# A change to a kernel

A Trainium2 kernel in raw Bass. Each change is traced through the code before it is run; then its result is given, and at the end why.

## The inputs

From the reference program:

~~~python
D_MODEL = 1024
BATCH = 1
SEQ = 1024
DEPTH = 1
ATT_HEADS = 8
ATT_HEAD_DIM = 64
ATT_WIDTH = ATT_HEADS * ATT_HEAD_DIM
Q_BLOCK = 128
CONV_WIDTH = 512
CONV_TAPS = 31
SC_WIDTH = 512
SC_TAPS = 3
N_BRANCH = 3
_IN_SIZES = (ATT_WIDTH, ATT_WIDTH, ATT_WIDTH, ATT_HEADS,
             CONV_WIDTH, CONV_WIDTH, SC_WIDTH, SC_WIDTH, SC_WIDTH)
IN_COLS = sum(_IN_SIZES)
IN_SPLITS = [sum(_IN_SIZES[:i + 1]) for i in range(len(_IN_SIZES) - 1)]
N_EXPERTS = 32
N_GROUPS = 8
EXPERTS_PER_GROUP = N_EXPERTS // N_GROUPS
TOP_K = 2
EXPERT_FF = 512
DISPATCH_BLOCK = 256
DEEPNORM_ALPHA = (2 * DEPTH) ** 0.25
DEEPNORM_BETA = (8 * DEPTH) ** -0.25
LN_EPS = 1e-5
kernel_name = "fox_conformer_shortconv_grouped_moe_deepnorm"
_drawn_inputs = setup_inputs
def setup_inputs(seed: int = 0) -> dict:
    key = jax.random.key(seed)
    ks = jax.random.split(key, 24)
    f32 = jnp.float32
    L, D = DEPTH, D_MODEL
    nrm = lambda k, shape: jax.random.normal(k, shape, f32)
    x = nrm(ks[0], (BATCH, SEQ, D))
    w_in = nrm(ks[1], (L, D, IN_COLS)) * D ** -0.5
    b_forget = 3.0 + 0.1 * nrm(ks[2], (L, ATT_HEADS))
    conv_w = nrm(ks[3], (L, CONV_TAPS, CONV_WIDTH)) * CONV_TAPS ** -0.5
    conv_b = 0.02 * nrm(ks[4], (L, CONV_WIDTH))
    conv_ln_g = 1.0 + 0.02 * nrm(ks[5], (L, CONV_WIDTH))
    conv_ln_b = 0.02 * nrm(ks[6], (L, CONV_WIDTH))
    sc_w = nrm(ks[7], (L, SC_TAPS, SC_WIDTH)) * SC_TAPS ** -0.5
    w_branch = nrm(ks[8], (L, N_BRANCH, ATT_WIDTH, D)) * (ATT_WIDTH ** -0.5 * DEEPNORM_BETA)
    w_gate = nrm(ks[9], (L, N_BRANCH, D, D)) * D ** -0.5
    b_gate = 0.02 * nrm(ks[10], (L, N_BRANCH, D))
    w_out = nrm(ks[11], (L, D, D)) * (D ** -0.5 * DEEPNORM_BETA)
    ln1_g = 1.0 + 0.02 * nrm(ks[12], (L, D))
    ln1_b = 0.02 * nrm(ks[13], (L, D))
    w_up = nrm(ks[14], (L, N_EXPERTS, D, 2 * EXPERT_FF)) * D ** -0.5
    w_down = nrm(ks[15], (L, N_EXPERTS, EXPERT_FF, D)) * (EXPERT_FF ** -0.5 * DEEPNORM_BETA)
    ln2_g = 1.0 + 0.02 * nrm(ks[16], (L, D))
    ln2_b = 0.02 * nrm(ks[17], (L, D))
    w_router = nrm(ks[18], (D, N_EXPERTS)) * D ** -0.5
    b_router = 0.01 * nrm(ks[19], (N_EXPERTS,))
    return {"x": x, "w_in": w_in, "b_forget": b_forget, "conv_w": conv_w,
            "conv_b": conv_b, "conv_ln_g": conv_ln_g, "conv_ln_b": conv_ln_b,
            "sc_w": sc_w, "w_branch": w_branch, "w_gate": w_gate, "b_gate": b_gate,
            "w_out": w_out, "ln1_g": ln1_g, "ln1_b": ln1_b, "w_up": w_up,
            "w_down": w_down, "ln2_g": ln2_g, "ln2_b": ln2_b,
            "w_router": w_router, "b_router": b_router}
def setup_inputs(seed=0):
    import zlib
    import numpy as np
    out = dict(_drawn_inputs(seed))
    spreads = {}
    factors = {'b_forget': 34.808,
     'conv_b': 3.859,
     'conv_ln_g': 4.329,
     'conv_ln_b': 7.729,
     'b_gate': 5.446,
     'ln2_g': 8.203,
     'ln2_b': 8.23}
    for name, (base, spread) in spreads.items():
        noise = np.random.default_rng([zlib.crc32(name.encode()), seed]).standard_normal(out[name].shape)
        drawn = base * np.exp(spread * noise) if base else spread * noise
        out[name] = __import__('jax').numpy.asarray(drawn.astype(out[name].dtype))
    for name, factor in factors.items():
        out[name] = (out[name] * factor).astype(out[name].dtype)
    return out
~~~

## The kernel

This version passes the check below. Parts that the changes do not touch are left out, as marked.

~~~python
import numpy as np
import concourse.bass as bass
from concourse import mybir
from contextlib import ExitStack
FP32 = mybir.dt.float32
FP32R = mybir.dt.float32r
BF16 = mybir.dt.bfloat16
I32 = mybir.dt.int32
ALU = mybir.AluOpType
ACT = mybir.ActivationFunctionType
AX = mybir.AxisListType
P = 128
SEQ = 1024
D = 1024
KT = D // P
TT = SEQ // P
HALF = 512
HEADS, DH = 8, 64
W = 512
CT = W // P
CTAPS, STAPS = 31, 3
NBR = 3
# ... lines 23 to 25 left out
KC = 4
RING = 4
RING5 = 3
ROW_CONVW = 0
ROW_SCW = CTAPS
ROW_CONVB = ROW_SCW + STAPS
ROW_LNG = ROW_CONVB + 1
ROW_LNB = ROW_LNG + 1
ROW_BGATE = ROW_LNB + 1
ROWS = ROW_BGATE + NBR * D // W
NE, NG, EPG, TOPK = 32, 8, 4, 2
FF = 512
NBLK = NE + (SEQ * TOPK) // P
NB1 = NBLK + 1
NO_TOK, NO_ROW = 4 * SEQ, 8 * SEQ
UPT, DNT = D // P, FF // P
XT = UPT + DNT
RRAW, RSPL = 12, 6
ALPHA = 2.0 ** 0.25
EPS = 1e-5
MASKED = -1e30
KB = 1024
PASSES = 3
CONV_LINKS = CTAPS + STAPS
LN_D = 5
KINDS = ("g", "a", "c", "h", "b", "q", "k", "v")
COL = dict(g=G0, a=A0, c=C0, h=H0, b=B0, q=Q0, k=K0, v=V0)
NCH = 2 * len(KINDS)
RAW2 = 16 * CT * NCH // RING
def program(nc, x, w_in, b_forget, conv_w, conv_b, conv_ln_g, conv_ln_b, sc_w,
# ... lines 56 to 59 left out
    def at(name, shape, dtype, kb):
        return nc.alloc_sbuf_tensor_at(name, shape, dtype, offset=base + int(kb * KB))
    def sem(name):
        return ctx.enter_context(nc.semaphore(name))
    with ctx:
        ctx.enter_context(nc.sbuf_tensor("whole_map", [P, 207 * KB // 4], FP32))
# ... lines 66 to 95 left out
        stat = at("stat", [P, 2, 16], FP32, 206.125)
        eps = at("eps", [P, 1], FP32, 206.0625)
# ... lines 98 to 100 left out
        AUG = DH + 2
# ... lines 102 to 122 left out
        x1 = at("x1", [P, D], FP32, 128)
# ... lines 124 to 135 left out
        biota = at("biota", [P, NB1], FP32, 68.75)
        ones_e = at("ones_e", [P, NE], FP32, 69)
        tokm = at("tokm", [P, TT], FP32, 69.125)
        rowm = at("rowm", [P, TOPK, TT], FP32, 69.25)
        iota_p = at("iota_p", [P, P], FP32, 69.5)
        prb = at("prb", [P, TT, NE], FP32, 112)
        p2 = at("p2", [P, TT, NE], FP32, 113)
# ... lines 143 to 154 left out
        gates = at("gates", [P, TOPK, TT], FP32, 125.5)
# ... lines 156 to 159 left out
        bmap = at("bmap", [P, NBLK, NE], FP32, 127)
        by_rank = at("by_rank", [P, TOPK, TT, P], FP32, 48)
        by_blk = at("by_blk", [P, TOPK, TT, NB1], FP32, 56)
        vals = at("vals", [P, TOPK, TT, 3, NB1], FP32, 133)
        expert_i = at("expert_i", [P, NBLK], I32, 203)
        last_i = at("last_i", [P, 1], I32, 203.1875)
        tail_i = at("tail_i", [P, 1], I32, 203.9375)
        tok_tab = at("tok_tab", [P, NB1], I32, 203.21875)
        row_tab = at("row_tab", [P, NB1], I32, 203.4375)
        gate_tab = at("gate_tab", [P, NB1], FP32, 203.65625)
        tok_i = at("tok_i", [P, 1], I32, 203.875)
        row_i = at("row_i", [P, 1], I32, 203.90625)
# ... lines 172 to 178 left out
        ye = at("ye", [P, D], FP32, 76)
        e_first = at("e_first", [P, UPT, D], FP32, 80)
        sil = at("sil", [P, FF], FP32, 112)
        hid = at("hid", [P, FF], FP32, 114)
        e_raw = at("e_raw", [P, RRAW, D], FP32, 144)
        comb = at("comb", [P, TT, D], FP32, 80)
        zout = at("zout", [P, 2, D], FP32, 116)
        lng2 = at("lng2", [P, D], FP32, 124)
        lnb2 = at("lnb2", [P, D], FP32, 128)
        ps = ctx.enter_context(nc.psum_tensor("ps", [P, 8, HALF], FP32))
        forget_d = nc.dram_tensor("forget_d", [HEADS, 2, 2, SEQ], FP32, kind="Internal").ap()
        conv_d = nc.dram_tensor("conv_d", [W, SEQ], FP32, kind="Internal").ap()
        sc_d = nc.dram_tensor("sc_d", [W, SEQ], FP32, kind="Internal").ap()
        x1_d = nc.dram_tensor("x1_d", [SEQ, D], FP32, kind="Internal").ap()
        y_d = nc.dram_tensor("y_d", [TOPK * SEQ, D], FP32, kind="Internal").ap()
        rows_in, wf_in, forget_out = sem("rows_in"), sem("wf_in"), sem("forget_out")
        consts, pads, xt_t, xt_h, xt_l = sem("consts"), sem("pads"), sem("xt_t"), sem("xt_h"), sem("xt_l")
        cols_t, cols_ok, wf_h, wf_l, f_mm, f_act, f_dve = (sem(n) for n in (
# ... lines 197 to 215 left out
        ms_h, ms_l, y_mm, y1_ok, ln6, x1_ok, x1_out = (sem(n) for n in (
            "ms_h", "ms_l", "y_mm", "y1_ok", "ln6", "x1_ok", "x1_out"))
        rt_t1, rt_c, rt_m, rt_lc, rt_mm, lg_ok = (sem(n) for n in ("rt_t1", "rt_c", "rt_m", "rt_lc", "rt_mm", "lg_ok"))
        r_const, r_chain, r_exp, r_sel, r_cnt, r_vals, r_tab, r_done = (sem(n) for n in (
            "r_const", "r_chain", "r_exp", "r_sel", "r_cnt", "r_vals", "r_tab", "r_done"))
        eraw_in = [sem(f"eraw_in{i}") for i in range(RRAW)]
        e_h, e_used = sem("e_h"), sem("e_used")
        e_all = sem("e_all")
        e_l = sem("e_l")
        first_in = [sem(f"first_in{s}") for s in range(UPT)]
        xg_zero, tok_ok, row_ok, xg_in = sem("xg_zero"), sem("tok_ok"), sem("row_ok"), sem("xg_in")
        tx_ok, xe_h, xe_l, sil_ok, hid_ok = sem("tx_ok"), sem("xe_h"), sem("xe_l"), sem("sil_ok"), sem("hid_ok")
        th_ok, ht_h, ht_l, ye_ok, ye_out = sem("th_ok"), sem("ht_h"), sem("ht_l"), sem("ye_ok"), sem("ye_out")
        par9_in, comb_in, comb_s = sem("par9_in"), sem("comb_in"), sem("comb_s")
        add1 = [sem(f"add1_{t}") for t in range(4)]
        add2 = [sem(f"add2_{t}") for t in range(TT)]
        ln9, out_ok, out_dma = sem("ln9"), sem("out_ok"), [sem("out_dma0"), sem("out_dma1")]
        std3, std6, std9 = sem("std3"), sem("std6"), sem("std9")
        passed_sp, passed_pool, passed_dve, passed_pe = (sem(n) for n in ("passed_sp", "passed_pool", "passed_dve", "passed_pe"))
        block = ctx.enter_context(nc.Block())
        def flat(b, n=2):
            return ps[:, b:b + n, :].rearrange("p a b -> p (a b)")
        def tiles(b, n=2):
            return ps[:, b:b + n, :].rearrange("p a (k n) -> p (a k) n", n=P)
        def bank3(t):
            return (4, 5, 0, 1, 2, 3, 6, 7)[t]
        def nkeys(r):
            return 2 * (r // 2) + 2
        @block.sync
        def _(sp):
# ... lines 246 to 306 left out
            sp.dma_start(lng1[:], ln1_g[0].partition_broadcast(P)).then_inc(par6_in, 16)
            sp.dma_start(lnb1[:], ln1_b[0].partition_broadcast(P)).then_inc(par6_in, 16)
            def load(n, s0, src):
                sp.wait_ge(e_l, n + 1)
                sp.dma_start(e_raw[:, s0, :], src).then_inc(eraw_in[s0], 16)
            sp.dma_start(x_res[:], x[0, 0:P, :]).then_inc(xres_in, 16)
            for s in range(XT):
                load(s, s, w_up[0, 1, s * P:(s + 1) * P, :] if s < UPT else w_down[0, 0, (s - UPT) * P:(s - UPT + 1) * P, :])
            sp.wait_ge(x1_ok, 1)
            sp.dma_start(x1_d[0:P, :], x1[:]).then_inc(x1_out, 16)
            with nc.sync.Fori(1, TT) as t:
                sp.wait_ge(y1_ok, t + 1)
                sp.dma_start(x_res[:], x[0, bass.ds(t * P, P), :]).then_inc(xres_in, 16)
                sp.wait_ge(x1_ok, t + 1)
                sp.dma_start(x1_d[bass.ds(t * P, P), :], x1[:]).then_inc(x1_out, 16)
            sp.wait_ge(ms_l, 2 * TT)
            for s in range(UPT):
# ... lines 324 to 326 left out
            def load_step(b, n0):
                up_e = nc.sync.value_load(expert_i[0:1, bass.ds(b, 1)], min_val=0, max_val=NE - 1)
                dn_e = nc.sync.value_load(expert_i[0:1, bass.ds(b - 1, 1)], min_val=0, max_val=NE - 1)
                for s in range(XT):
                    if s < UPT:
                        src = w_up[0, bass.ds(up_e, 1), s * P:(s + 1) * P, :]
                    else:
                        src = w_down[0, bass.ds(dn_e, 1), (s - UPT) * P:(s - UPT + 1) * P, :]
                    load(n0 + s, s, src.rearrange("a p n -> (a p) n"))
            load_step(2, XT)
            sp.dma_start(lng2[:], ln2_g[0].partition_broadcast(P)).then_inc(par9_in, 16)
            sp.dma_start(lnb2[:], ln2_b[0].partition_broadcast(P)).then_inc(par9_in, 16)
            sp.wait_ge(x1_out, 16 * TT)
            sp.dma_start(comb[:], x1_d.rearrange("(t p) n -> p t n", p=P)).then_inc(comb_in, 16)
            with nc.sync.Fori(3, last_b + 1) as b:
                load_step(b, (b - 1) * XT)
            last_e = nc.sync.value_load(expert_i[0:1, bass.ds(last_b, 1)], min_val=0, max_val=NE - 1)
            for s in range(DNT):
                src = w_down[0, bass.ds(last_e, 1), s * P:(s + 1) * P, :]
                load(last_b * XT + s, s, src.rearrange("a p n -> (a p) n"))
            for t in range(TT):
                sp.wait_ge(out_ok, t + 1)
                sp.dma_start(out[0, t * P:(t + 1) * P, :], zout[:, t % 2, :]).then_inc(out_dma[t % 2], 16)
            for u in range(2):
                sp.wait_ge(out_dma[u], 16 * TT // 2)
        @block.gpsimd
        def _(pool):
            pool.sem_inc(qk_l, 1)
            nc.gpsimd.memset(ident[:], 0.0).then_inc(consts, 1)
            nc.gpsimd.memset(mask_b[:, 0:P], 0.0).then_inc(consts, 1)
            nc.gpsimd.memset(mask_b[:, P:2 * P], MASKED).then_inc(consts, 1)
            pool.wait_ge(consts, 3)
            nc.gpsimd.affine_select(out=ident[:], in_=ident[:], compare_op=ALU.not_equal, fill=1.0,
# ... lines 360 to 370 left out
            with nc.gpsimd.Fori(0, HEADS // 2) as i:
                for u in range(2):
                    pool.wait_ge(qk_h, 2 * i + u + 1)
                    nc.gpsimd.tensor_tensor(qk_lo[:, u], qk_raw[:], qk_hi[:, u], ALU.subtract).then_inc(qk_l, 1)
            pool.wait_ge(merge_ok, NBR * KT + 1)
            pool.wait_ge(wo_l, KT)
            def steps(dst, pattern, base, channel_multiplier):
                nc.gpsimd.iota(dst, pattern, base=base, channel_multiplier=channel_multiplier,
                               allow_small_or_imprecise_dtypes=True).then_inc(r_const, 1)
            steps(kneg[:], [[0, TT], [0, NG], [-1, EPG]], EPG, 0)
            steps(gneg[:], [[0, TT], [-1, NG]], NG, 0)
            steps(thr[:], [[0, NE], [P, TT - 1]], P, 0)
            steps(biota[:], [[1, NB1]], 0, 0)
            steps(iota_p[:], [[1, P]], 0, 0)
            steps(tokm[:], [[P, TT]], -NO_TOK, 1)
            steps(rowm[:], [[SEQ, TOPK], [P, TT]], -NO_ROW, 1)
            nc.gpsimd.memset(one_b[:], 1.0).then_inc(r_const, 1)
            nc.gpsimd.memset(ones_e[:], 1.0).then_inc(r_const, 1)
            pool.wait_ge(r_const, 9)
            nc.gpsimd.affine_select(out=tri_b[:], in_=one_b[:], compare_op=ALU.is_ge, fill=0.0,
                                    base=-1, pattern=[[1, P]], channel_multiplier=-1).then_inc(r_const, 1)
            def gather(b):
                if not isinstance(b, int) or b > 0:
                    pool.wait_ge(xg_in, 16 * b)
                    pool.sem_inc(passed_pool, 1)
                nc.gpsimd.tensor_copy(tok_i[:], tok_tab[:, bass.ds(b, 1)]).then_inc(tok_ok, 1)
                pool.wait_ge(tok_ok, b + 1)
                pool.wait_ge(tx_ok, b + 1)
                pool.sem_inc(passed_pool, 1)
                nc.gpsimd.indirect_dma_start(out=xg[:], out_offset=None, in_=x1_d,
                                             in_offset=bass.IndirectOffsetOnAxis(ap=tok_i[:], axis=0),
                                             bounds_check=SEQ - 1, oob_is_err=False).then_inc(xg_in, 16)
            def scatter(b1):
                if not isinstance(b1, int):
                    pool.wait_ge(ye_out, 16 * (b1 - 1))
                    pool.sem_inc(passed_pool, 1)
                nc.gpsimd.tensor_copy(row_i[:], row_tab[:, bass.ds(b1 - 1, 1)]).then_inc(row_ok, 1)
                pool.wait_ge(row_ok, b1)
                pool.wait_ge(ye_ok, b1 + 1)
                pool.sem_inc(passed_pool, 1)
                nc.gpsimd.indirect_dma_start(out=y_d, out_offset=bass.IndirectOffsetOnAxis(ap=row_i[:], axis=0),
                                             in_=ye[:], in_offset=None,
                                             bounds_check=TOPK * SEQ - 1, oob_is_err=False).then_inc(ye_out, 16)
            pool.wait_ge(r_vals, 1)
            pool.wait_ge(y_mm, TT)
            pool.wait_ge(r_tab, 1)
            nc.gpsimd.memset(xg[:], 0.0).then_inc(xg_zero, 1)
            pool.wait_ge(x1_out, 16 * TT)
            pool.wait_ge(xg_zero, 1)
            pool.wait_ge(r_done, 1)
            tail = nc.gpsimd.value_load(tail_i[0:1, 0:1], min_val=NE - 3, max_val=NBLK - 3)
            for b in range(3):
                gather(b)
            pool.wait_ge(comb_in, 16)
            nc.gpsimd.tensor_scalar(comb[:], comb[:], ALPHA, None, ALU.mult).then_inc(comb_s, 1)
            gather(3)
            scatter(1)
            gather(4)
            with nc.gpsimd.Fori(5, tail + 4) as b:
                scatter(b - 3)
                gather(b)
            for k in range(3):
                scatter(tail + 1 + k)
            pool.wait_ge(ye_out, 16 * (tail + 3))
            pool.wait_ge(comb_s, 1)
            pool.sem_inc(passed_pool, 1)
            def add(k, t, done):
                row = k * SEQ + t * P
                pool.dma_start(comb[:, t, :], y_d[row:row + P, :], accum_op=ALU.add).then_inc(done, 16)
            for t in range(TT + 1):
                if t < TT:
                    add(0, t, add1[t % 4])
                if t >= 1:
                    pool.wait_ge(add1[(t - 1) % 4], 16 * ((t - 1) // 4 + 1))
                    add(1, t - 1, add2[t - 1])
        @block.tensor
        def _(pe):
            def product(o, terms, nk, cut, start, stop):
                for k in nk:
                    for n, (st, mv) in enumerate(terms):
                        for h, c0, c1 in cut:
                            last = nc.tensor.matmul(o(h, c1 - c0), st(k), mv(k, c0, c1),
                                                    start=start and k == nk[0] and n == 0,
                                                    stop=h in stop and k == nk[-1] and n == PASSES - 1)
                return last
            HALVES = ((0, 0, HALF), (1, HALF, 2 * HALF))
# ... lines 457 to 518 left out
            def transpose_p(i, t):
                n = i * 2 * TT + t
                pe.wait_ge(norm_ok, n + 1)
                pe.wait_ge(pt_l, n + 1)
                for k in range(nkeys(t % TT)):
                    last = nc.tensor.transpose(tiles(4)[:, k, :], prob[:, t % 2, k * P:(k + 1) * P], ident[:])
                last.then_inc(t_ok, 1)
# ... lines 526 to 590 left out
            def route_x(t):
                pe.wait_ge(x1_ok, t + 1)
                pe.wait_ge(rt_c, t + 1)
                for k in range(KT):
                    last = nc.tensor.transpose(tiles(4)[:, k, :], x1[:, k * P:(k + 1) * P], ident[:])
                last.then_inc(rt_t1, 1)
            def route_mm(t):
                pe.wait_ge(rt_c, t + 2)
                for k in range(KT):
                    last = nc.tensor.matmul(ps[0:NE, 7, 0:P], w_rt[:, k, :], x1t[:, k, :], start=k == 0, stop=k == KT - 1)
                last.then_inc(rt_m, 1)
            def route_t(t):
                pe.wait_ge(rt_lc, t + 1)
                pe.wait_ge(lg_ok, t + 1)
                pe.sem_inc(passed_pe, 1)
                nc.tensor.transpose(ps[:, 6, 0:NE], lg_t[:], ident[0:NE, 0:NE]).then_inc(rt_mm, 1)
            SPLIT = 6
# ... lines 608 to 621 left out
            route_mm(TT - 1)
            route_t(TT - 1)
            pe.wait_ge(r_sel, 1)
            pe.wait_ge(r_const, 10)
            selv = sel_b[:].rearrange("p t e -> p (t e)")
            nc.tensor.matmul(ps[:, 0, 0:TT * NE], tri_b[:], selv, start=True, stop=True)
            nc.tensor.matmul(ps[:, 1, 0:TT * NE], one_b[:], selv, start=True, stop=True).then_inc(r_cnt, 1)
            pe.wait_ge(r_vals, 1)
            for k in range(TOPK):
                for t in range(TT):
                    last = nc.tensor.matmul(ps[:, 7, 0:3 * NB1], by_rank[:, k, t, :], vals[:, k, t].rearrange("p c b -> p (c b)"),
                                            start=k == 0 and t == 0, stop=k == TOPK - 1 and t == TT - 1)
            last.then_inc(r_tab, 1)
            def weights(n, s0, stat, s, banks, nk):
                pe.wait_ge(e_all, n + 1)
                sh, sl = stat
                for m, (st, w) in enumerate(((sh, e_hi), (sh, e_lo), (sl, e_hi))):
                    for h in range(2):
                        last = nc.tensor.matmul(ps[:, banks + h, :], st[:, s, :], w[:, s0 % RSPL, h * HALF:(h + 1) * HALF],
                                                start=s == 0 and m == 0, stop=s == nk - 1 and m == PASSES - 1)
                last.then_inc(e_used, 1)
            def transpose_x(b):
                pe.wait_ge(xg_in, 16 * (b + 1))
                for k in range(KT):
                    last = nc.tensor.transpose(tiles(4)[:, k, :], xg[:, k * P:(k + 1) * P], ident[:])
                last.then_inc(tx_ok, 1)
            def transpose_h(b):
                pe.wait_ge(hid_ok, b + 1)
                for k in range(DNT):
                    last = nc.tensor.transpose(ps[:, 6, k * P:(k + 1) * P], hid[:, k * P:(k + 1) * P], ident[:])
                last.then_inc(th_ok, 1)
# ... lines 653 to 680 left out
        def _(act):
# ... lines 682 to 730 left out
            def split_qk(head, u):
                act.wait_ge(qk_in, 48 * (head + 1))
                nc.scalar.activation(qk_hi[:, u], qk_raw[:], ACT.Copy).then_inc(qk_h, 1)
            def exponential(i, g):
                n, cut = i * 2 * TT + g, nkeys(g % TT) * P
                act.wait_ge(max_ok, n + 1)
                nc.scalar.activation(prob[:, g % 2, 0:cut], flat(2 * (g % 2))[:, 0:cut], ACT.Exp,
                                     bias=rmax[:, g % 2:g % 2 + 1], accum_out=rsum[:, g % 2:g % 2 + 1]).then_inc(exp_ok, 1)
            def split_pt(i, t):
                r = t % TT
                act.wait_ge(t_ok, i * 2 * TT + t + 1)
                nc.scalar.activation(pt_hi[:, t // 2 % 2, 0:nkeys(r), (r % 2) * P:(r % 2 + 1) * P], tiles(4)[:, 0:nkeys(r), :],
                                     ACT.Copy).then_inc(pt_h, 1)
            def output(i, t):
                u, r = t // TT, t % TT - 1
                act.wait_ge(o_ok, i * TT + (t + 1) // 2)
                nc.scalar.activation(qkv[u * DH:(u + 1) * DH, bass.ds(i, 1), r * P:(r + 2) * P].rearrange("p a n -> p (a n)"),
                                     ps[u * DH:(u + 1) * DH, 6, 0:2 * P], ACT.Copy).then_inc(o_out, 1)
            def split_v(i, half):
                act.wait_ge(v_t, 2 * i + half + 1)
                nc.scalar.activation(v_hi[:, half * KC:(half + 1) * KC, :], tiles(7, 1), ACT.Copy).then_inc(v_h, 1)
# ... lines 752 to 776 left out
                def chunk(i, c):
                    act.wait_ge(raw_in[c], RAW2 + 16 * (m * KT + i + 1))
                    act.wait_ge(used5, (m * KT + i) * RING5 + c + 1)
                    nc.scalar.activation(w_hi[:, c], w_raw[:, c], ACT.Copy).then_inc(hi5, 1)
                def gate(i):
                    act.wait_ge(used5, (m * KT + i) * RING5 + 2 + RING5)
                    act.wait_ge(merge_ok, m * KT + i + 1)
                    bias = cols[:].rearrange("p r j -> p (r j)")[:, bass.ds(i + (ROW_BGATE + 2 * m) * CT, 1)]
                    nc.scalar.activation(gate_s[:], flat(0), ACT.Sigmoid, bias=bias).then_inc(gate_ok, 1)
# ... lines 786 to 801 left out
            def split_ms(t):
                nc.scalar.activation(ms_hi[:], merged[:, :, bass.ds(t * P, P)], ACT.Copy).then_inc(ms_h, 1)
            def norm6(t):
                act.wait_ge(ln6, LN_D * t + 3)
                nc.scalar.activation(stat[:, 0, 14:15], stat[:, 0, 13:14], ACT.Sqrt, bias=eps[:]).then_inc(std6, 1)
            def copy_x1t(t):
                act.wait_ge(rt_t1, t + 1)
                nc.scalar.activation(x1t[:], tiles(4), ACT.Copy).then_inc(rt_c, 1)
            def split_wo(k):
                act.wait_ge(wo_in[k % 4], 16 * (k // 4 + 1))
                nc.scalar.activation(wo_hi[:, k, :], wo_raw[:, k % 4, :], ACT.Copy).then_inc(wo_h, 1)
# ... lines 813 to 819 left out
            def copy_logits(t):
                act.wait_ge(rt_m, t + 1)
                nc.scalar.activation(lg_t[:], ps[0:NE, 7, 0:P], ACT.Copy).then_inc(rt_lc, 1)
# ... lines 823 to 838 left out
            def split_first(s):
                act.wait_ge(first_in[s], 32)
                act.wait_ge(e_used, s + 1)
                nc.scalar.activation(e_hi[:, s % RSPL, :], e_first[:, s, :], ACT.Copy).then_inc(e_h, 1)
            def split(b, s):
                act.wait_ge(eraw_in[s], 16 * b)
                act.wait_ge(e_used, UPT + (b - 1) * XT + s + 1)
                nc.scalar.activation(e_hi[:, (UPT + s) % RSPL, :], e_raw[:, s, :], ACT.Copy).then_inc(e_h, 1)
            def split_x(b):
                act.wait_ge(tx_ok, b + 2)
                nc.scalar.activation(xe_hi[:], tiles(4), ACT.Copy).then_inc(xe_h, 1)
            def silu(b, n_up):
                act.wait_ge(e_used, n_up + RSPL)
                nc.scalar.activation(sil[:], ps[:, 1, :], ACT.Silu).then_inc(sil_ok, 1)
            def split_h(b):
                act.wait_ge(th_ok, b + 1)
                nc.scalar.activation(ht_hi[:], tiles(6, 1), ACT.Copy).then_inc(ht_h, 1)
            def result(b1, extra=0):
                act.wait_ge(e_used, UPT + b1 * XT + RSPL - extra)
                if not isinstance(b1, int):
                    act.wait_ge(ye_out, 16 * (b1 - 1))
                nc.scalar.activation(ye[:], flat(2), ACT.Copy, scale=gate_tab[:, bass.ds(b1 - 1, 1)]).then_inc(ye_ok, 1)
# ... lines 861 to 885 left out
            split_h(tail + 2)
            result(tail + 3, UPT)
            for t in range(TT):
                st = stat[:, t % 2, :]
                act.wait_ge(ln9, LN_D * t + 3)
                nc.scalar.activation(st[:, 14:15], st[:, 13:14], ACT.Sqrt, bias=eps[:]).then_inc(std9, 1)
        @block.vector
        def _(dve):
            def col(row, j):
                return cols[:].rearrange("p r j -> p (r j)")[:, bass.ds(j + row * CT, 1)]
            class Chain:
                def __init__(self, s, start=0):
                    self.s, self.start, self.n = s, start, 0
                def __call__(self, ins):
                    ins.then_inc(self.s, 1)
                    self.wait()
                def wait(self):
                    self.n += 1
                    dve.wait_ge(self.s, self.start + self.n)
# ... lines 905 to 910 left out
            dve.sem_inc(merge_ok, 1)
            dve.sem_inc(y1_ok, 1)
            dve.sem_inc(lg_ok, 1)
            dve.sem_inc(e_l, RRAW)
            for t in range(TT):
                dve.wait_ge(xt_h, t + 1)
                cut = xt_hi[:, :, t * P:(t + 1) * P]
# ... lines 918 to 980 left out
            def maximum(i, g):
                dve.wait_ge(s_ok, i * 2 * TT + g + 1)
                nc.vector.tensor_reduce(rmax[:, g % 2:g % 2 + 1], flat(2 * (g % 2))[:, 0:nkeys(g % TT) * P], AX.X, ALU.max,
                                        negate=True).then_inc(max_ok, 1)
            def normalize(i, g):
                n = i * 2 * TT + g
                dve.wait_ge(exp_ok, n + 1)
                nc.vector.reciprocal(rinv[:, g % 2:g % 2 + 1], rsum[:, g % 2:g % 2 + 1]).then_inc(inv_ok, 1)
                dve.wait_ge(inv_ok, n + 1)
                cut = prob[:, g % 2, 0:nkeys(g % TT) * P]
                nc.vector.tensor_scalar(cut, cut, rinv[:, g % 2:g % 2 + 1], None, ALU.mult).then_inc(norm_ok, 1)
            def split_pt(i, t):
                r = t % TT
                dve.wait_ge(pt_h, i * 2 * TT + t + 1)
                cut = (slice(None), t // 2 % 2, slice(0, nkeys(r)), slice((r % 2) * P, (r % 2 + 1) * P))
                nc.vector.tensor_tensor(pt_lo[cut], tiles(4)[:, 0:nkeys(r), :], pt_hi[cut], ALU.subtract).then_inc(pt_l, 1)
            def split_v(i, half):
                dve.wait_ge(v_h, 2 * i + half + 1)
                cut = (slice(None), slice(half * KC, (half + 1) * KC))
                nc.vector.tensor_tensor(v_lo[cut], tiles(7, 1), v_hi[cut], ALU.subtract).then_inc(v_l, 1)
# ... lines 1001 to 1015 left out
            def split_wo(k):
                dve.wait_ge(wo_h, k + 1)
                nc.vector.tensor_tensor(wo_lo[:, k, :], wo_raw[:, k % 4, :], wo_hi[:, k, :], ALU.subtract).then_inc(wo_l, 1)
            def split5(m, i, c):
                dve.wait_ge(hi5, (m * KT + i) * RING5 + c + 1)
                nc.vector.tensor_tensor(w_lo[:, c], w_raw[:, c], w_hi[:, c], ALU.subtract).then_inc(lo5, 1)
# ... lines 1022 to 1049 left out
            def split_ms(t):
                dve.wait_ge(ms_h, t + 1)
                for k in (0, KC):
                    nc.vector.tensor_tensor(ms_lo[:, k:k + KC], merged[:, k:k + KC, bass.ds(t * P, P)], ms_hi[:, k:k + KC],
                                            ALU.subtract).then_inc(ms_l, 1)
            def centre(src, st, gain, link, std, count):
                link(nc.vector.bn_stats(st[:, 0:6], src[:, 0:HALF]))
                nc.vector.bn_stats(st[:, 6:12], src[:, HALF:D]).then_inc(link.s, 1)
                link.wait()
                dve.sem_inc(passed_dve, 1)
                link(nc.vector.bn_aggr(st[:, 12:14], st[:, 0:12]))
                link(nc.vector.scalar_tensor_tensor(src, src, st[:, 12:13], gain, ALU.subtract, ALU.mult))
                dve.wait_ge(std, count)
                link(nc.vector.reciprocal(st[:, 14:15], st[:, 14:15]))
            def residual(t):
                dve.wait_ge(y_mm, t + 1)
                dve.wait_ge(xres_in, 16 * (t + 1))
                nc.vector.scalar_tensor_tensor(y1[:], x_res[:], ALPHA, flat(0), ALU.mult, ALU.add).then_inc(y1_ok, 1)
                dve.wait_ge(y1_ok, t + 2)
            def norm6(t, x1_used):
                link = Chain(ln6, LN_D * t)
                centre(y1[:], stat[:, 0, :], lng1[:], link, std6, t + 1)
                assert link.n == LN_D
                if x1_used:
                    dve.wait_ge(rt_t1, t)
                    dve.wait_ge(x1_out, 16 * t)
                nc.vector.scalar_tensor_tensor(x1[:], y1[:], stat[:, 0, 14:15], lnb1[:], ALU.mult, ALU.add).then_inc(x1_ok, 1)
            def take_logits(t):
                dve.wait_ge(rt_mm, t + 1)
                nc.vector.tensor_tensor(logits[:, bass.ds(t, 1), :].rearrange("p a n -> p (a n)"), ps[:, 6, 0:NE],
                                        b_rt[:], ALU.add).then_inc(lg_ok, 1)
# ... lines 1081 to 1099 left out
            take_logits(TT - 1)
            link = Chain(r_chain)
            dve.wait_ge(lg_ok, TT + 1)
            dve.wait_ge(r_const, 10)
            def wide(v, n):
                return v.unsqueeze(len(v.shape)).to_broadcast(list(v.shape) + [n])
            def groups(v):
                return v[:].rearrange("p t (g e) -> p t g e", e=EPG)
            V = nc.vector
# ... lines 1109 to 1164 left out
            def by_tile(v):
                return v.unsqueeze(1).to_broadcast([P, TT, NE])
# ... lines 1167 to 1176 left out
            for k in range(TOPK):
                link(V.tensor_tensor(by_rank[:, k], iota_p[:].unsqueeze(1).to_broadcast([P, TT, P]), wide(rank_f[:, k, :], P), ALU.is_equal))
                link(V.tensor_tensor(by_blk[:, k], biota[:].unsqueeze(1).to_broadcast([P, TT, NB1]), wide(blk_f[:, k, :], NB1), ALU.is_equal))
                for c, v in enumerate((tokm[:], rowm[:, k, :], gates[:, k, :])):
                    link(V.tensor_tensor(vals[:, k, :, c, :], by_blk[:, k], wide(v, NB1), ALU.mult))
            dve.sem_inc(r_vals, 1)
            link(V.tensor_scalar(inc32, upto, float(NE), None, ALU.add))
            dve.wait_ge(x1_out, 16 * TT)
            link(V.tensor_tensor(bmap[:], wide(biota[:, 0:NBLK], NE), inc32.unsqueeze(1).to_broadcast([P, NBLK, NE]), ALU.is_ge))
            link(V.tensor_reduce(rt_u[:].rearrange("p t e -> p (t e)")[:, 0:NBLK], bmap[:], AX.X, ALU.add))
            link(V.scalar_tensor_tensor(rt_t[:].rearrange("p t e -> p (t e)")[:, 0:NBLK], biota[:, 0:NBLK], float(NE), biota[:, 0:NBLK], ALU.is_lt, ALU.mult))
            link(V.tensor_tensor(rt_u[:].rearrange("p t e -> p (t e)")[:, 0:NBLK], rt_u[:].rearrange("p t e -> p (t e)")[:, 0:NBLK],
                                 rt_t[:].rearrange("p t e -> p (t e)")[:, 0:NBLK], ALU.add))
            link(V.tensor_scalar(expert_i[:], rt_u[:].rearrange("p t e -> p (t e)")[:, 0:NBLK], float(NE - 1), None, ALU.min))
            dve.wait_ge(r_tab, 1)
            tab = ps[:, 7, 0:3 * NB1].rearrange("p (c b) -> p c b", c=3)
            link(V.tensor_scalar(tok_tab[:], tab[:, 0, :], float(NO_TOK), None, ALU.add))
            link(V.tensor_scalar(row_tab[:], tab[:, 1, :], float(NO_ROW), None, ALU.add))
            link(V.tensor_copy(gate_tab[:], tab[:, 2, :]))
            dve.sem_inc(r_done, 1)
            def split_first(s):
                dve.wait_ge(e_h, s + 1)
                nc.vector.tensor_tensor(e_lo[:, s % RSPL, :], e_first[:, s, :], e_hi[:, s % RSPL, :], ALU.subtract).then_inc(e_all, 1)
            def split(n, s):
                dve.wait_ge(e_h, UPT + n + 1)
                sp_ = (UPT + s) % RSPL
                nc.vector.tensor_tensor(e_lo[:, sp_, :], e_raw[:, s, :], e_hi[:, sp_, :], ALU.subtract).then_inc(e_all, 1)
                dve.wait_ge(e_all, UPT + n + 1)
                dve.sem_inc(e_l, 1)
            def split_x(b):
                dve.wait_ge(xe_h, b + 1)
                nc.vector.tensor_tensor(xe_lo[:], tiles(4), xe_hi[:], ALU.subtract).then_inc(xe_l, 1)
            def hidden(b):
                dve.wait_ge(sil_ok, b + 1)
                nc.vector.tensor_tensor(hid[:], ps[:, 0, :], sil[:], ALU.mult).then_inc(hid_ok, 1)
            def split_h(b):
                dve.wait_ge(ht_h, b + 1)
                nc.vector.tensor_tensor(ht_lo[:], tiles(6, 1), ht_hi[:], ALU.subtract).then_inc(ht_l, 1)
# ... lines 1215 to 1229 left out
            for s in range(DNT):
                split(last_b * XT + s, s)
            split_h(last_b)
            dve.wait_ge(par9_in, 32)
            for t in range(TT):
                dve.wait_ge(add2[t], 16)
                centre(comb[:, t, :], stat[:, t % 2, :], lng2[:], Chain(ln9, LN_D * t), std9, t + 1)
                if t >= 2:
                    dve.wait_ge(out_dma[t % 2], 16 * (t // 2))
                nc.vector.scalar_tensor_tensor(zout[:, t % 2, :], comb[:, t, :], stat[:, t % 2, 14:15], lnb2[:],
                                               ALU.mult, ALU.add).then_inc(out_ok, 1)
_INS = ["x", "w_in", "b_forget", "conv_w", "conv_b", "conv_ln_g", "conv_ln_b", "sc_w", "w_branch", "w_gate",
        "b_gate", "w_out", "ln1_g", "ln1_b", "w_up", "w_down", "ln2_g", "ln2_b", "w_router", "b_router"]
def kernel(**inputs):
    import concourse.bacc as bacc
    from concourse.bass_utils import run_bass_kernel_spmd
    nc = bacc.Bacc("TRN2", target_bir_lowering=False, num_devices=1)
    arrays = {"in_" + n: np.ascontiguousarray(inputs[n]) for n in _INS}
    args = [nc.dram_tensor(n, a.shape, mybir.dt.from_np(a.dtype), kind="ExternalInput").ap() for n, a in arrays.items()]
    out = nc.dram_tensor("out_0", (1, SEQ, D), FP32, kind="ExternalOutput").ap()
    program(nc, *args, out)
    return run_bass_kernel_spmd(nc, [arrays], core_ids=[0]).results[0]["out_0"]
~~~

## The check

Each version is built for the chip and then run in the instruction-level simulator with its race detector on. The run must end, and the outputs must be finite and agree with the reference within bounds. A version can fail by a data race, a semaphore race, a deadlock, NaN or inf, wrong values, a read of memory that it has not written, or a refusal by the build. The simulator fills memory that was never written with NaN and refuses most reads of bytes that still belong to an earlier tile.

## Change 1, to the kernel above

~~~diff
--- before.py
+++ after.py
@@ -37,7 +37,7 @@
 FF = 512
 NBLK = NE + (SEQ * TOPK) // P
 NB1 = NBLK + 1
-NO_TOK, NO_ROW = 4 * SEQ, 8 * SEQ
+NO_TOK = 4 * SEQ
 UPT, DNT = D // P, FF // P
 XT = UPT + DNT
 RRAW, RSPL = 12, 6
@@ -136,7 +136,6 @@
         biota = at("biota", [P, NB1], FP32, 68.75)
         ones_e = at("ones_e", [P, NE], FP32, 69)
         tokm = at("tokm", [P, TT], FP32, 69.125)
-        rowm = at("rowm", [P, TOPK, TT], FP32, 69.25)
         iota_p = at("iota_p", [P, P], FP32, 69.5)
         prb = at("prb", [P, TT, NE], FP32, 112)
         p2 = at("p2", [P, TT, NE], FP32, 113)
@@ -160,12 +159,11 @@
         bmap = at("bmap", [P, NBLK, NE], FP32, 127)
         by_rank = at("by_rank", [P, TOPK, TT, P], FP32, 48)
         by_blk = at("by_blk", [P, TOPK, TT, NB1], FP32, 56)
-        vals = at("vals", [P, TOPK, TT, 3, NB1], FP32, 133)
+        vals = at("vals", [P, TOPK, TT, 2, NB1], FP32, 133)
         expert_i = at("expert_i", [P, NBLK], I32, 203)
         last_i = at("last_i", [P, 1], I32, 203.1875)
         tail_i = at("tail_i", [P, 1], I32, 203.9375)
         tok_tab = at("tok_tab", [P, NB1], I32, 203.21875)
-        row_tab = at("row_tab", [P, NB1], I32, 203.4375)
         gate_tab = at("gate_tab", [P, NB1], FP32, 203.65625)
         tok_i = at("tok_i", [P, 1], I32, 203.875)
         row_i = at("row_i", [P, 1], I32, 203.90625)
@@ -181,8 +179,11 @@
         sil = at("sil", [P, FF], FP32, 112)
         hid = at("hid", [P, FF], FP32, 114)
         e_raw = at("e_raw", [P, RRAW, D], FP32, 144)
-        comb = at("comb", [P, TT, D], FP32, 80)
-        zout = at("zout", [P, 2, D], FP32, 116)
+        x1_scaled = at("x1_scaled", [P, D], FP32, 192)
+        zin = at("zin", [P, TT, D], FP32, 80)
+        zout = at("zout", [P, 4, D], FP32, 144)
+        zsq = at("zsq", [P, D], FP32, 160)
+        zst = at("zst", [P, TT, 16], FP32, 164)
         lng2 = at("lng2", [P, D], FP32, 124)
         lnb2 = at("lnb2", [P, D], FP32, 128)
         ps = ctx.enter_context(nc.psum_tensor("ps", [P, 8, HALF], FP32))
@@ -190,7 +191,7 @@
         conv_d = nc.dram_tensor("conv_d", [W, SEQ], FP32, kind="Internal").ap()
         sc_d = nc.dram_tensor("sc_d", [W, SEQ], FP32, kind="Internal").ap()
         x1_d = nc.dram_tensor("x1_d", [SEQ, D], FP32, kind="Internal").ap()
-        y_d = nc.dram_tensor("y_d", [TOPK * SEQ, D], FP32, kind="Internal").ap()
+        z_d = nc.dram_tensor("z_d", [SEQ, D], FP32, kind="Internal").ap()
         rows_in, wf_in, forget_out = sem("rows_in"), sem("wf_in"), sem("forget_out")
         consts, pads, xt_t, xt_h, xt_l = sem("consts"), sem("pads"), sem("xt_t"), sem("xt_h"), sem("xt_l")
         cols_t, cols_ok, wf_h, wf_l, f_mm, f_act, f_dve = (sem(n) for n in (
@@ -221,15 +222,14 @@
         eraw_in = [sem(f"eraw_in{i}") for i in range(RRAW)]
         e_h, e_used = sem("e_h"), sem("e_used")
         e_all = sem("e_all")
-        e_l = sem("e_l")
         first_in = [sem(f"first_in{s}") for s in range(UPT)]
         xg_zero, tok_ok, row_ok, xg_in = sem("xg_zero"), sem("tok_ok"), sem("row_ok"), sem("xg_in")
         tx_ok, xe_h, xe_l, sil_ok, hid_ok = sem("tx_ok"), sem("xe_h"), sem("xe_l"), sem("sil_ok"), sem("hid_ok")
         th_ok, ht_h, ht_l, ye_ok, ye_out = sem("th_ok"), sem("ht_h"), sem("ht_l"), sem("ye_ok"), sem("ye_out")
-        par9_in, comb_in, comb_s = sem("par9_in"), sem("comb_in"), sem("comb_s")
-        add1 = [sem(f"add1_{t}") for t in range(4)]
-        add2 = [sem(f"add2_{t}") for t in range(TT)]
-        ln9, out_ok, out_dma = sem("ln9"), sem("out_ok"), [sem("out_dma0"), sem("out_dma1")]
+        par9_in, x1s_ok, z_init = sem("par9_in"), sem("x1s_ok"), sem("z_init")
+        z_in = [sem(f"z_in{t}") for t in range(TT)]
+        z_sum, z_mean, z_var, ln9 = sem("z_sum"), sem("z_mean"), sem("z_var"), sem("ln9")
+        out_ok, out_dma = sem("out_ok"), [sem(f"out_dma{u}") for u in range(4)]
         std3, std6, std9 = sem("std3"), sem("std6"), sem("std9")
         passed_sp, passed_pool, passed_dve, passed_pe = (sem(n) for n in ("passed_sp", "passed_pool", "passed_dve", "passed_pe"))
         block = ctx.enter_context(nc.Block())
@@ -307,7 +307,8 @@
             sp.dma_start(lng1[:], ln1_g[0].partition_broadcast(P)).then_inc(par6_in, 16)
             sp.dma_start(lnb1[:], ln1_b[0].partition_broadcast(P)).then_inc(par6_in, 16)
             def load(n, s0, src):
-                sp.wait_ge(e_l, n + 1)
+                if not isinstance(n, int) or n >= RRAW:
+                    sp.wait_ge(e_all, UPT + n - RRAW + 1)
                 sp.dma_start(e_raw[:, s0, :], src).then_inc(eraw_in[s0], 16)
             sp.dma_start(x_res[:], x[0, 0:P, :]).then_inc(xres_in, 16)
             for s in range(XT):
@@ -336,19 +337,20 @@
             load_step(2, XT)
             sp.dma_start(lng2[:], ln2_g[0].partition_broadcast(P)).then_inc(par9_in, 16)
             sp.dma_start(lnb2[:], ln2_b[0].partition_broadcast(P)).then_inc(par9_in, 16)
-            sp.wait_ge(x1_out, 16 * TT)
-            sp.dma_start(comb[:], x1_d.rearrange("(t p) n -> p t n", p=P)).then_inc(comb_in, 16)
             with nc.sync.Fori(3, last_b + 1) as b:
                 load_step(b, (b - 1) * XT)
             last_e = nc.sync.value_load(expert_i[0:1, bass.ds(last_b, 1)], min_val=0, max_val=NE - 1)
             for s in range(DNT):
                 src = w_down[0, bass.ds(last_e, 1), s * P:(s + 1) * P, :]
                 load(last_b * XT + s, s, src.rearrange("a p n -> (a p) n"))
+            sp.wait_ge(ye_out, 16 * (last_b + 1))
+            for t in range(TT):
+                sp.dma_start(zin[:, t, :], z_d[t * P:(t + 1) * P, :]).then_inc(z_in[t], 16)
             for t in range(TT):
                 sp.wait_ge(out_ok, t + 1)
-                sp.dma_start(out[0, t * P:(t + 1) * P, :], zout[:, t % 2, :]).then_inc(out_dma[t % 2], 16)
-            for u in range(2):
-                sp.wait_ge(out_dma[u], 16 * TT // 2)
+                sp.dma_start(out[0, t * P:(t + 1) * P, :], zout[:, t % 4, :]).then_inc(out_dma[t % 4], 16)
+            for u in range(4):
+                sp.wait_ge(out_dma[u], 16 * TT // 4)
         @block.gpsimd
         def _(pool):
             pool.sem_inc(qk_l, 1)
@@ -383,12 +385,18 @@
             steps(biota[:], [[1, NB1]], 0, 0)
             steps(iota_p[:], [[1, P]], 0, 0)
             steps(tokm[:], [[P, TT]], -NO_TOK, 1)
-            steps(rowm[:], [[SEQ, TOPK], [P, TT]], -NO_ROW, 1)
             nc.gpsimd.memset(one_b[:], 1.0).then_inc(r_const, 1)
             nc.gpsimd.memset(ones_e[:], 1.0).then_inc(r_const, 1)
-            pool.wait_ge(r_const, 9)
+            pool.wait_ge(r_const, 8)
             nc.gpsimd.affine_select(out=tri_b[:], in_=one_b[:], compare_op=ALU.is_ge, fill=0.0,
                                     base=-1, pattern=[[1, P]], channel_multiplier=-1).then_inc(r_const, 1)
+            with nc.gpsimd.Fori(0, TT) as t:
+                pool.wait_ge(x1_ok, t + 1)
+                pool.wait_ge(z_init, 16 * t)
+                pool.sem_inc(passed_pool, 1)
+                nc.gpsimd.tensor_scalar(x1_scaled[:], x1[:], ALPHA, None, ALU.mult).then_inc(x1s_ok, 1)
+                pool.wait_ge(x1s_ok, t + 1)
+                pool.dma_start(z_d[bass.ds(t * P, P), :], x1_scaled[:]).then_inc(z_init, 16)
             def gather(b):
                 if not isinstance(b, int) or b > 0:
                     pool.wait_ge(xg_in, 16 * b)
@@ -404,13 +412,13 @@
                 if not isinstance(b1, int):
                     pool.wait_ge(ye_out, 16 * (b1 - 1))
                     pool.sem_inc(passed_pool, 1)
-                nc.gpsimd.tensor_copy(row_i[:], row_tab[:, bass.ds(b1 - 1, 1)]).then_inc(row_ok, 1)
+                nc.gpsimd.tensor_copy(row_i[:], tok_tab[:, bass.ds(b1 - 1, 1)]).then_inc(row_ok, 1)
                 pool.wait_ge(row_ok, b1)
                 pool.wait_ge(ye_ok, b1 + 1)
                 pool.sem_inc(passed_pool, 1)
-                nc.gpsimd.indirect_dma_start(out=y_d, out_offset=bass.IndirectOffsetOnAxis(ap=row_i[:], axis=0),
-                                             in_=ye[:], in_offset=None,
-                                             bounds_check=TOPK * SEQ - 1, oob_is_err=False).then_inc(ye_out, 16)
+                nc.gpsimd.indirect_dma_start(out=z_d, out_offset=bass.IndirectOffsetOnAxis(ap=row_i[:], axis=0),
+                                             in_=ye[:], in_offset=None, compute_op=ALU.add,
+                                             bounds_check=SEQ - 1, oob_is_err=False).then_inc(ye_out, 16)
             pool.wait_ge(r_vals, 1)
             pool.wait_ge(y_mm, TT)
             pool.wait_ge(r_tab, 1)
@@ -421,8 +429,7 @@
             tail = nc.gpsimd.value_load(tail_i[0:1, 0:1], min_val=NE - 3, max_val=NBLK - 3)
             for b in range(3):
                 gather(b)
-            pool.wait_ge(comb_in, 16)
-            nc.gpsimd.tensor_scalar(comb[:], comb[:], ALPHA, None, ALU.mult).then_inc(comb_s, 1)
+            pool.wait_ge(z_init, 16 * TT)
             gather(3)
             scatter(1)
             gather(4)
@@ -431,18 +438,6 @@
                 gather(b)
             for k in range(3):
                 scatter(tail + 1 + k)
-            pool.wait_ge(ye_out, 16 * (tail + 3))
-            pool.wait_ge(comb_s, 1)
-            pool.sem_inc(passed_pool, 1)
-            def add(k, t, done):
-                row = k * SEQ + t * P
-                pool.dma_start(comb[:, t, :], y_d[row:row + P, :], accum_op=ALU.add).then_inc(done, 16)
-            for t in range(TT + 1):
-                if t < TT:
-                    add(0, t, add1[t % 4])
-                if t >= 1:
-                    pool.wait_ge(add1[(t - 1) % 4], 16 * ((t - 1) // 4 + 1))
-                    add(1, t - 1, add2[t - 1])
         @block.tensor
         def _(pe):
             def product(o, terms, nk, cut, start, stop):
@@ -622,14 +617,14 @@
             route_mm(TT - 1)
             route_t(TT - 1)
             pe.wait_ge(r_sel, 1)
-            pe.wait_ge(r_const, 10)
+            pe.wait_ge(r_const, 9)
             selv = sel_b[:].rearrange("p t e -> p (t e)")
             nc.tensor.matmul(ps[:, 0, 0:TT * NE], tri_b[:], selv, start=True, stop=True)
             nc.tensor.matmul(ps[:, 1, 0:TT * NE], one_b[:], selv, start=True, stop=True).then_inc(r_cnt, 1)
             pe.wait_ge(r_vals, 1)
             for k in range(TOPK):
                 for t in range(TT):
-                    last = nc.tensor.matmul(ps[:, 7, 0:3 * NB1], by_rank[:, k, t, :], vals[:, k, t].rearrange("p c b -> p (c b)"),
+                    last = nc.tensor.matmul(ps[:, 7, 0:2 * NB1], by_rank[:, k, t, :], vals[:, k, t].rearrange("p c b -> p (c b)"),
                                             start=k == 0 and t == 0, stop=k == TOPK - 1 and t == TT - 1)
             last.then_inc(r_tab, 1)
             def weights(n, s0, stat, s, banks, nk):
@@ -886,9 +881,15 @@
             split_h(tail + 2)
             result(tail + 3, UPT)
             for t in range(TT):
-                st = stat[:, t % 2, :]
-                act.wait_ge(ln9, LN_D * t + 3)
-                nc.scalar.activation(st[:, 14:15], st[:, 13:14], ACT.Sqrt, bias=eps[:]).then_inc(std9, 1)
+                st = zst[:, t, :]
+                act.wait_ge(z_in[t], 16)
+                nc.scalar.activation(zsq[:], zin[:, t, :], ACT.Copy, accum_out=st[:, 0:1]).then_inc(z_sum, 1)
+                act.wait_ge(z_sum, t + 1)
+                nc.scalar.activation(st[:, 1:2], st[:, 0:1], ACT.Copy, scale=-1.0 / D).then_inc(z_mean, 1)
+                act.wait_ge(z_mean, t + 1)
+                nc.scalar.activation(zsq[:], zin[:, t, :], ACT.Square, bias=st[:, 1:2], accum_out=st[:, 2:3]).then_inc(z_var, 1)
+                act.wait_ge(z_var, t + 1)
+                nc.scalar.activation(st[:, 3:4], st[:, 2:3], ACT.Sqrt, scale=1.0 / D, bias=eps[:]).then_inc(std9, 1)
         @block.vector
         def _(dve):
             def col(row, j):
@@ -911,7 +912,6 @@
             dve.sem_inc(merge_ok, 1)
             dve.sem_inc(y1_ok, 1)
             dve.sem_inc(lg_ok, 1)
-            dve.sem_inc(e_l, RRAW)
             for t in range(TT):
                 dve.wait_ge(xt_h, t + 1)
                 cut = xt_hi[:, :, t * P:(t + 1) * P]
@@ -1073,6 +1073,7 @@
                 if x1_used:
                     dve.wait_ge(rt_t1, t)
                     dve.wait_ge(x1_out, 16 * t)
+                    dve.wait_ge(x1s_ok, t)
                 nc.vector.scalar_tensor_tensor(x1[:], y1[:], stat[:, 0, 14:15], lnb1[:], ALU.mult, ALU.add).then_inc(x1_ok, 1)
             def take_logits(t):
                 dve.wait_ge(rt_mm, t + 1)
@@ -1100,7 +1101,7 @@
             take_logits(TT - 1)
             link = Chain(r_chain)
             dve.wait_ge(lg_ok, TT + 1)
-            dve.wait_ge(r_const, 10)
+            dve.wait_ge(r_const, 9)
             def wide(v, n):
                 return v.unsqueeze(len(v.shape)).to_broadcast(list(v.shape) + [n])
             def groups(v):
@@ -1177,7 +1178,7 @@
             for k in range(TOPK):
                 link(V.tensor_tensor(by_rank[:, k], iota_p[:].unsqueeze(1).to_broadcast([P, TT, P]), wide(rank_f[:, k, :], P), ALU.is_equal))
                 link(V.tensor_tensor(by_blk[:, k], biota[:].unsqueeze(1).to_broadcast([P, TT, NB1]), wide(blk_f[:, k, :], NB1), ALU.is_equal))
-                for c, v in enumerate((tokm[:], rowm[:, k, :], gates[:, k, :])):
+                for c, v in enumerate((tokm[:], gates[:, k, :])):
                     link(V.tensor_tensor(vals[:, k, :, c, :], by_blk[:, k], wide(v, NB1), ALU.mult))
             dve.sem_inc(r_vals, 1)
             link(V.tensor_scalar(inc32, upto, float(NE), None, ALU.add))
@@ -1189,10 +1190,9 @@
                                  rt_t[:].rearrange("p t e -> p (t e)")[:, 0:NBLK], ALU.add))
             link(V.tensor_scalar(expert_i[:], rt_u[:].rearrange("p t e -> p (t e)")[:, 0:NBLK], float(NE - 1), None, ALU.min))
             dve.wait_ge(r_tab, 1)
-            tab = ps[:, 7, 0:3 * NB1].rearrange("p (c b) -> p c b", c=3)
+            tab = ps[:, 7, 0:2 * NB1].rearrange("p (c b) -> p c b", c=2)
             link(V.tensor_scalar(tok_tab[:], tab[:, 0, :], float(NO_TOK), None, ALU.add))
-            link(V.tensor_scalar(row_tab[:], tab[:, 1, :], float(NO_ROW), None, ALU.add))
-            link(V.tensor_copy(gate_tab[:], tab[:, 2, :]))
+            link(V.tensor_copy(gate_tab[:], tab[:, 1, :]))
             dve.sem_inc(r_done, 1)
             def split_first(s):
                 dve.wait_ge(e_h, s + 1)
@@ -1201,8 +1201,6 @@
                 dve.wait_ge(e_h, UPT + n + 1)
                 sp_ = (UPT + s) % RSPL
                 nc.vector.tensor_tensor(e_lo[:, sp_, :], e_raw[:, s, :], e_hi[:, sp_, :], ALU.subtract).then_inc(e_all, 1)
-                dve.wait_ge(e_all, UPT + n + 1)
-                dve.sem_inc(e_l, 1)
             def split_x(b):
                 dve.wait_ge(xe_h, b + 1)
                 nc.vector.tensor_tensor(xe_lo[:], tiles(4), xe_hi[:], ALU.subtract).then_inc(xe_l, 1)
@@ -1230,14 +1228,17 @@
             for s in range(DNT):
                 split(last_b * XT + s, s)
             split_h(last_b)
+            link = Chain(ln9)
             dve.wait_ge(par9_in, 32)
             for t in range(TT):
-                dve.wait_ge(add2[t], 16)
-                centre(comb[:, t, :], stat[:, t % 2, :], lng2[:], Chain(ln9, LN_D * t), std9, t + 1)
-                if t >= 2:
-                    dve.wait_ge(out_dma[t % 2], 16 * (t // 2))
-                nc.vector.scalar_tensor_tensor(zout[:, t % 2, :], comb[:, t, :], stat[:, t % 2, 14:15], lnb2[:],
-                                               ALU.mult, ALU.add).then_inc(out_ok, 1)
+                st, z = zst[:, t, :], zout[:, t % 4, :]
+                if t >= 4:
+                    dve.wait_ge(out_dma[t % 4], 16)
+                dve.wait_ge(z_mean, t + 1)
+                link(nc.vector.scalar_tensor_tensor(z, zin[:, t, :], st[:, 1:2], lng2[:], ALU.add, ALU.mult))
+                dve.wait_ge(std9, t + 1)
+                link(nc.vector.reciprocal(st[:, 4:5], st[:, 3:4]))
+                nc.vector.scalar_tensor_tensor(z, z, st[:, 4:5], lnb2[:], ALU.mult, ALU.add).then_inc(out_ok, 1)
 _INS = ["x", "w_in", "b_forget", "conv_w", "conv_b", "conv_ln_g", "conv_ln_b", "sc_w", "w_branch", "w_gate",
         "b_gate", "w_out", "ln1_g", "ln1_b", "w_up", "w_down", "ln2_g", "ln2_b", "w_router", "b_router"]
 def kernel(**inputs):
~~~

### Trace

1. The hunks in order.
   - Constants: `NO_ROW` goes.
   - Buffers: `rowm` and `row_tab` go; `vals` shrinks from 3 columns to 2. `comb` and the two-slot `zout` are replaced by `x1_scaled` (192 KB), `zin` (80), four-slot `zout` (144), `zsq` (160) and `zst` (164).
   - DRAM: `y_d` becomes `z_d`, of SEQ rows.
   - Semaphores: `e_l`, `comb_*`, `add*` go; `x1s_ok`, `z_init`, `z_in`, `z_sum`, `z_mean`, `z_var` and four `out_dma` come.
   - SP: `load` waits on `e_all`; the `comb` load goes; `zin` loads and four-slot output come.
   - Pool: the `r_const` count falls by one; a loop scales `x1` into `z_d`; scatters accumulate into `z_d`; the add tail goes.
   - PE: `r_const` 9, table matmul `2 * NB1` wide.
   - ACT: final statistics.
   - DVE: `e_l` goes, `norm6` waits `x1s_ok`, `r_const` 9, two table columns, new final norm.

2. Does the `r_const` count still add up? Six `steps` (kneg, gneg, thr, biota, iota_p, tokm) and two memsets make 8; `affine_select` makes 9. The waits are 8, 9 and 9. Closed.

3. Does `load` still protect `e_raw`? RRAW = XT = 12, UPT = 8. Load n = 12 waits `e_all` at 8 + 12 - 12 + 1 = 9, the DVE split of n = 0 from the same slot. n = 23 waits for 20, the split of n = 11. Each split first waits `e_h` at UPT + n + 1, so ACT has also read the slot. The first 12 loads formerly waited on a count granted at DVE's start, so no data order was lost. The removed `dve.wait_ge(e_all, UPT + n + 1)` guarded only the `e_l` increment; an `e_lo` slot is rewritten only behind `e_h`, `e_used` and PE's own `e_all` wait. It holds.

4. Do accumulating scatters collide? Real entries carry token numbers 0 to 1023; empty ones give 4096, above `bounds_check=SEQ - 1`. A token's two choices lie in different experts, hence in different blocks. `scatter(1)` follows `pool.wait_ge(z_init, 16 * TT)` = 128. Looped b1 = 2 waits `ye_out` 16, and b1 = tail + 3 waits 16 * (tail + 2). The Trainium skill warns that an accumulate reads its destination and writes later, so another write in between is lost unless the earlier DMA's semaphore is awaited; those waits do that.

5. Does SP read `z_d` too early? Scatters number tail + 3. ACT ends with `split_h(tail + 2)` where DVE has `split_h(last_b)`, so `16 * (last_b + 1)` is the full count. The definition of `last_b` is left out, but this pairing fixes it.

6. Final norm. ACT waits `z_in[t]`, sums, waits `z_sum`, negates the mean, waits `z_mean`, squares, waits `z_var`, takes the root. DVE waits `z_mean` before `st[:, 1:2]` and `std9` before `st[:, 3:4]`; two links per tile advance `ln9` to 16. For t = 4 to 7, `out_dma[t % 4]` at 16 frees the slot; the closing wait is 32 for each of four. `zout`, `zsq` and `zst` lie over `e_raw` slots 0 to 5, whose last readers precede the last `ye_out` through `e_all`, `e_used` and `ye_ok`. Sound as printed.

7. `x1_scaled` occupies 192 to 196 KB, directly after `e_raw` (144 + 48). Other tenants there are in left-out allocations, so no claim is made. Its reuse is covered: trip t waits `z_init` 16 * t, and the DMA waits `x1s_ok` t + 1.

8. New reader of `x1`: `nc.gpsimd.tensor_scalar(x1_scaled[:], x1[:], ...)`. Trip 0 waits `x1_ok` 1. DVE's write of tile 1 waits `x1s_ok` 1, of tile 4 waits 4, and of tile 7 waits 7. So every rewrite through `norm6` follows the read. No later `norm6` covers the eighth read, which raises `x1s_ok` to 8.

9. Who next writes 128 to 132 KB after tile 7? `bmap` starts at 127 KB and has NBLK * NE * 4 = 48 * 32 * 4 = 6144 bytes per partition, so it runs from 127 to 133 KB and covers all of `x1`. DVE writes it in `link(V.tensor_tensor(bmap[:], ...))`, guarded by `dve.wait_ge(x1_out, 16 * TT)`. That wait covers the SP store of `x1` to `x1_d`; PE's transposes are covered through the logits.

10. Is Pool's eighth read ordered before that write by another path? Pool's signals around it are `x1s_ok` (8) and `z_init` (128). `z_init` is awaited only by Pool, `x1s_ok` by Pool and by `norm6` up to 7. DVE's `r_const` 9 is met by increments ahead of the Pool loop. `lg_ok` passes through PE and ACT, and `x1_out` comes from SP's DMA. Pool's `xg_zero` and gathers stand after its own wait for `r_vals`; DVE raises `r_vals` before `bmap` and waits for none of them in the printed lines. `r_tab` is awaited only after `bmap`. The hidden DVE lines of the routing chain are unchanged, so a wait on the new semaphore cannot be among them, and Pool formerly issued nothing between its `affine_select` and its `r_vals` wait that they could await. The read therefore stays unordered with the write.

11. `lnb2`, also at 128 KB, is a separate case. SP issues it after `load_step(2, XT)`, whose waits on `e_all` reach 20. That needs PE to have used block 0's weights with gathered rows, and `gather(0)` follows the Pool loop. This one is ordered.

12. Weighing. The accumulate path and the final norm hold. The missing order is structural: on no schedule does a semaphore place Pool's read of tile 7 of `x1` before DVE's `bmap` write over the same bytes. The routing arithmetic between them may let the read finish first in time, keeping the values right, but a race detector judges by ordering. The forecast is a data race on SBUF between `x1` and `bmap`.

Verdict before the run: it fails with a data race (chance of passing: 8 in 100).

### Result

The version failed with a data race.

~~~text
RaceCondition: Single-core race (core 0)
WRITE(bmap_141) without proper synchronization with prior op READ(x1_105) which is Pool instruction #54, but this WRITE is only synchronized with Pool instructions through #52.
Prior Instruction I-993 :  PL TensorScalarPtr out=[dt.float32@x1_scaled_164_set:[[1024, 128], [1, 1024]]] in=[dt.float32@x1_105_set:[[1024, 128], [1, 1024]], 1.189207115002721] op0=AluOpType.mult reverse0=False op1=AluOpType.bypass reverse1=False apply_transpose=False is_tensor_scalar_addr=False is_scalar_tensor_tensor=False is_tensor_tensor_scan=False negate_second_output=False  update:S[x1s_ok]++1
Current Instruction I-6020 : DVE TensorTensor wait:S[x1_out]>=128 out=[dt.float32@bmap_141_set:[[1536, 128], [1, 1536]]] in=[dt.float32@biota_118_set:[[49, 128], [1, 48], [0, 32]], dt.float32@ev_133_set+160:[[256, 128], [0, 48], [1, 32]]] op=AluOpType.is_ge  update:S[r_chain]++1
~~~

## Trying a fix

Step 10 of the trace found this fault. READ(x1_105), Pool #54, is its eighth read, raising `x1s_ok` to 8; I-6020 is the `bmap` write, waiting only for `x1_out` 128. That write needs `x1s_ok` at `TT`; `norm6` has no ninth turn to supply it.

~~~diff
--- before.py
+++ after.py
@@ -1184,4 +1184,5 @@
             link(V.tensor_scalar(inc32, upto, float(NE), None, ALU.add))
             dve.wait_ge(x1_out, 16 * TT)
+            dve.wait_ge(x1s_ok, TT)
             link(V.tensor_tensor(bmap[:], wide(biota[:, 0:NBLK], NE), inc32.unsqueeze(1).to_broadcast([P, NBLK, NE]), ALU.is_ge))
             link(V.tensor_reduce(rt_u[:].rearrange("p t e -> p (t e)")[:, 0:NBLK], bmap[:], AX.X, ALU.add))
~~~

`x1s_ok` reaches 8 only when all eight scalings have completed, so `bmap` is written after Pool's last read of `x1`. Pool's loop stands before its `r_vals` wait and needs only `x1_ok` and its own DMAs, so no cycle forms. The remaining risk is a later fault that this one hid: the `x1_scaled` bytes in a left-out allocation, the accumulating scatters or the new final norm, none of which the first run reached. Chance of passing: 84 in 100.

The patched version ran through, but was refused by a rule of the check.

~~~text
negative_wait: it waits on a semaphore against a negative constant, or a register that may be negative, for which a chip waits for ever: leave such a wait out: ['SP_tmp_866', 'SP_tmp_874', 'SP_tmp_882']
~~~

### A second try, on top of the first

The race report is gone and the run went through, so the first cause was right; the refusal concerns waits that change 1 also added. All three names are SP's, where `load` now waits for `UPT + n - RRAW + 1`, that is `n - 3`. The message names no line. For `load(last_b * XT + s, s, ...)` the constants are -3, -2, -1 and 0: three below zero, likely because the left-out bound of `last_b` admits 0. A repair must keep every constant at zero or above without freeing a slot early. Waiting for `n - min(s0, 3)` gives slots 0 to 3 slot 3's count, `XT` times a block index, and leaves slots 4 to 11 alone. Changing `load` covers both register callers. The other new waits, those on `ye_out`, `x1_ok`, `z_init` and `x1s_ok` among them, subtract nothing.

~~~diff
--- before.py
+++ after.py
@@ -309,5 +309,5 @@
             def load(n, s0, src):
                 if not isinstance(n, int) or n >= RRAW:
-                    sp.wait_ge(e_all, UPT + n - RRAW + 1)
+                    sp.wait_ge(e_all, n - min(s0, RRAW - UPT - 1))
                 sp.dma_start(e_raw[:, s0, :], src).then_inc(eraw_in[s0], 16)
             sp.dma_start(x_res[:], x[0, 0:P, :]).then_inc(xres_in, 16)
~~~

Each count is at least the old one, so no slot is overwritten early. Slots 0 to 3 now wait until slot 3 of the preceding round has been split; that round's loads are already issued and the split needs none of the waiting ones, so no deadlock arises. The smallest constant becomes 0 where it was -3. The risk is that the check bounds the register lower than supposed, or names another left-out wait. Chance of passing: 86 in 100.

The patched version passed the check.

The run confirms both waits together, in the simulator and not on a chip, though not the guessed bound of `last_b`. The first cures the race; the second answers the refusal by adding order: slots 0 to 2 wait for slot 3's split, an order that the data does not need. That this makes no deadlock rests also on left-out ACT, DVE and PE lines; the pass bears it out. "none of which the first run reached" is false: I-993 had written `x1_scaled`. "only `x1_ok` and its own DMAs" omits Pool's own `x1s_ok` wait.

## Why change 1 failed

Engines run independently, and the Trainium skill's architecture overview calls unsynchronized access to the same memory a real hazard. Before the change Pool never read `x1`: `ALPHA` was applied to `comb`, so the guard on SP's stores was enough beside PE's path through the logits.

The repair's wait cures the race because the increment rides on the reading instruction.

The chip has the same gap: a late Pool read would put `bmap` values into the last tile's residual in `z_d`. The routing chain before `bmap` makes a hit unlikely; not run.

The second run refused a wait on the check's own rule: no constant or register in a wait may be negative, since a chip would wait for ever. The change dropped `e_l`, whose head start of `RRAW` had let `load` wait for `n + 1`; counting on `e_all`, it waited for `n - 3`. The check goes by what the register may hold: in a run `tail` is at least 29, by the `min_val` of its load, and `last_b`, by the pairing in step 5, at least 31, so those waits were positive. The second patch therefore satisfies the check's rule and removes no fault that a chip would meet. That the refused waits are those of the `last_b` loads is inferred from their count, since the bound of `last_b` is left out.

The trace in hindsight. The forecast was right, and by the real cause. Step 10 decided it, on the ranges in step 9: 6144 bytes agrees with the 1536 elements in the message, and the awaited `x1s_ok` maximum of 7 is correct. Both steps hold.

Step 3 holds on data order, but checked `load` only at n = 12 and 23 and not at the least value that the register form admits, which the second run refused.

Step 10 rests partly on left-out DVE routing lines, which it excluded by argument; "only synchronized with Pool instructions through #52" agrees with it. Step 5 inferred `last_b` from paired `split_h` calls. Step 7 left other tenants of 192 to 196 KB open; the patched version keeps `x1_scaled` there and passes, so the simulator finds no fault in it. The same pass bears out steps 4 to 6, in the simulator only.

To carry over. When a change gives a buffer a reader on a new engine, look past the loop that refills it to every other tensor placed over its bytes, and check that the first overwriter is ordered after the last read, here by a wait for 8 and not 7. When a wait's count subtracts, check it also at the least value that its register may hold.
